# A change to a kernel

A Trainium2 kernel in Tile. Each change is traced through the code before it is run; then its result is given, and at the end why.

## The inputs

From the reference program:

~~~python
D_MODEL = 1024
BATCH = 1
SEQ = 2048
DEPTH = 1
GRID_W = 64
CTX_LEN = 256
N_MIXERS = 4
N_MOD = 6
EPS = 1e-6
FFN_HIDDEN = -(-8 * D_MODEL // (3 * 256)) * 256
GLA_HEADS = 4
GLA_QK = D_MODEL // 2
GLA_VD = D_MODEL
GLA_DK = GLA_QK // GLA_HEADS
GLA_DV = GLA_VD // GLA_HEADS
GLA_RANK = 16
GLA_GATE_NORM = 16.0
GLA_CHUNK = 64
GLA_IN = 2 * GLA_QK + GLA_VD + D_MODEL + 2 * GLA_RANK
HY_SHORT = 3
HY_BANDS = 16
HY_EMB = 1 + 2 * HY_BANDS
HY_FILTER_DIM = 64
HY_DECAY_TARGET = 1e-2
HY_FAST_DECAY = 0.3
HY_SLOW_DECAY = 1.5
ML_HEADS = 4
ML_INNER = 2 * D_MODEL
ML_DH = ML_INNER // ML_HEADS
ML_BLOCK = 4
ML_NBLOCKS = ML_INNER // ML_BLOCK
ML_CONV = 3
ML_CHUNK = 64
S5_GROUP = 16
S5_GROUPS = D_MODEL // S5_GROUP
S5_STATE = 64
S5_DT_MIN = 1e-3
S5_DT_MAX = 1e-1
N_GLA = (DEPTH + 3) // N_MIXERS
N_HY = (DEPTH + 2) // N_MIXERS
N_ML = (DEPTH + 1) // N_MIXERS
N_S5 = DEPTH // N_MIXERS
kernel_name = 'hybrid_gla_hyena_mlstm_s5_trunk'
~~~

The reference program's inputs, by name, type and shape:

~~~text
x: float32 [1, 2048, 1024]
c: float32 [1, 1024]
ctx: float32 [1, 256, 1024]
c_ctx: float32 [1024]
mod_w: float32 [1, 1024, 6144]
mod_b: float32 [1, 6144]
norm_g: float32 [1, 4, 1024]
ffn_w_in: float32 [1, 1024, 5632]
ffn_w_out: float32 [1, 2816, 1024]
gla_w_in: float32 [1, 1024, 3104]
gla_w_gate: float32 [1, 2, 16, 512]
gla_b_gate: float32 [1, 2, 512]
gla_norm_g: float32 [1, 256]
gla_w_out: float32 [1, 1024, 1024]
hy_w_in: float32 [0, 1024, 3072]
hy_conv_w: float32 [0, 3, 3072]
hy_conv_b: float32 [0, 3072]
hy_f_w1: float32 [0, 33, 64]
hy_f_b1: float32 [0, 64]
hy_f_w2: float32 [0, 64, 64]
hy_f_b2: float32 [0, 64]
hy_f_w3: float32 [0, 64, 2048]
hy_f_freq: float32 [0, 64]
hy_f_bias: float32 [0, 1024]
hy_w_out: float32 [0, 1024, 1024]
ml_w_in: float32 [0, 1024, 4096]
ml_conv_w: float32 [0, 3, 2048]
ml_conv_b: float32 [0, 2048]
ml_w_q: float32 [0, 512, 4, 4]
ml_w_k: float32 [0, 512, 4, 4]
ml_w_v: float32 [0, 512, 4, 4]
ml_w_gates: float32 [0, 2, 6144, 8]
ml_b_gates: float32 [0, 2, 8]
ml_norm_g: float32 [0, 2048]
ml_skip: float32 [0, 2048]
ml_w_out: float32 [0, 2048, 1024]
s5_lam_re: float32 [0, 2, 64, 64]
s5_lam_im: float32 [0, 2, 64, 64]
s5_log_dt: float32 [0, 2, 64]
s5_b_re: float32 [0, 64, 64, 16]
s5_b_im: float32 [0, 64, 64, 16]
s5_c_re: float32 [0, 64, 16, 64]
s5_c_im: float32 [0, 64, 16, 64]
s5_d: float32 [0, 1024]
s5_w_glu: float32 [0, 1024, 2048]
~~~

## The kernel

This version passes the check below. Parts that the changes do not touch are left out, as marked.

~~~python
from contextlib import ExitStack
import concourse.bass as bass
from concourse import mybir
from concourse.masks import make_identity
from concourse._compat import with_exitstack
F32 = mybir.dt.float32
F32R = mybir.dt.float32r
I32 = mybir.dt.int32
AF = mybir.ActivationFunctionType
ALU = mybir.AluOpType
PSUM = bass.MemoryType.PSUM
DRAM = bass.MemoryType.DRAM
D = 1024
S = 2048
SC = 256
F = 2816
H = 4
DK = 128
DV = 256
EPS = 1e-6
KT = D // 128
GT = 512
NG = S // GT
NC_ = S // 128
FT = F // 128
NFP = FT // 2
# ... lines 27 to 33 stand in the diff
    cst = ctx.enter_context(tc.tile_pool(name="cst", bufs=1))
    dram = ctx.enter_context(tc.tile_pool(name="dram", bufs=1, space=DRAM))
# ... lines 36 to 42 stand in the diff
    l1_d = [dram.tile([128, D], F32, name=f"l1_d{c}") for c in range(NC_)]
    op_d = [dram.tile([128, D], F32, name=f"op_d{c}") for c in range(NC_)]
    ub_d = [dram.tile([128, D], F32, name=f"ub_d{c}") for c in range(NC_)]
    qb_d = [dram.tile([128, H, 128], F32, name=f"qb_d{c}") for c in range(NC_)]
    ident = cst.tile([128, 128], F32, name="ident")
    make_identity(nc, ident)
    col = cst.tile([128, 100], F32, name="col")
    sync.dma_start(out=col, in_=cols)
    ones = cst.tile([128, 128], F32, name="ones")
    nc.gpsimd.memset(ones, 1.0)
    nhalf = cst.tile([128, 4], F32, name="nhalf")
    nc.gpsimd.memset(nhalf, -0.5)
    mcol = cst.tile([128, 3, 3, KT], F32, name="mcol")
    A_d = [dram.tile([1, D], F32, name=f"A_d{j}") for j in range(2)]
    lnDb = cst.tile([128, NC_ + 2, H, 2], F32, name="lnDb")
    fb = cst.tile([128, NC_, H], F32, name="fb")
    pT = ExitStack()
    tbp = pT.enter_context(tc.tile_pool(name="tbp", bufs=1))
    Tb = tbp.tile([128, H, DV], F32, name="Tb")
    def split(src, hi, lo, e_hi="act"):
        if e_hi == "act":
            nc.scalar.copy(out=hi, in_=src)
        else:
            nc.vector.tensor_copy(out=hi, in_=src)
        nc.vector.tensor_sub(out=lo, in0=src, in1=hi.bitcast(F32))
    def rstd_of(pool, ss, n, width, tag):
        m = pool.tile([128, n], F32, name="m" + tag, tag="m" + tag, bufs=3)
        nc.gpsimd.tensor_scalar(out=m, in0=ss, scalar1=1.0 / width, scalar2=EPS, op0=ALU.mult, op1=ALU.add)
        rs = pool.tile([128, n], F32, name="r" + tag, tag="r" + tag, bufs=3)
        nc.gpsimd.tensor_tensor(out=rs, in0=m, in1=nhalf[:, 0:n], op=ALU.pow)
        return rs
    def mm3(ps, ahi, alo, bhi, blo, start, stop):
        nc.tensor.matmul(out=ps, lhsT=ahi, rhs=bhi, start=start, stop=False)
        nc.tensor.matmul(out=ps, lhsT=ahi, rhs=blo, start=False, stop=False)
        nc.tensor.matmul(out=ps, lhsT=alo, rhs=bhi, start=False, stop=stop)
    def norm_tile(pool, src, rtag):
# ... lines 79 to 81 left out
        rs = rstd_of(pool, ss, 1, float(D), rtag)
        nc.vector.tensor_scalar_mul(out=junk, in0=src, scalar1=rs[:, 0:1])
        return junk
    def transp_mod(psp, ptag, nb, xhs, k, dst, sc, sh):
        n = len(xhs)
        tp = psp.tile([128, 512], F32, name="tp", tag=ptag, bufs=nb)
        for t in range(n):
            nc.tensor.transpose(out=tp[:, 128 * t:128 * t + 128], in_=xhs[t][:, 128 * k:128 * k + 128], identity=ident)
        nc.scalar.activation(out=dst, in_=tp[:, 0:128 * n], func=AF.Identity, scale=sc, bias=sh)
    p1 = ExitStack()
    p1t = ExitStack()
    hk = p1t.enter_context(tc.tile_pool(name="hk", bufs=2, side="right"))
    wp = p1t.enter_context(tc.tile_pool(name="wp", bufs=2, side="right"))
    c1 = p1.enter_context(tc.tile_pool(name="c1", bufs=1))
    hp = p1.enter_context(tc.tile_pool(name="hp", bufs=2))
    def norm_rows(src, nt):
        xhs = []
        for t in range(nt):
            xt = hp.tile([128, D], F32, name="xt", tag="xt", bufs=2)
            sync.dma_start(out=xt, in_=src[128 * t:128 * t + 128, :])
            xhs.append(norm_tile(hp, xt, "a"))
        return xhs
# ... lines 104 to 111 left out
    with tc.tile_pool(name="pro", bufs=1) as pro, tc.tile_pool(name="prop", bufs=1, space=PSUM) as prop:
        pm = [prop.tile([128, 512], F32, name=f"pm{n}") for n in range(3)]
        macc = [pro.tile([128, 512], F32, name=f"macc{a}") for a in range(2)]
        for k in range(KT):
# ... lines 116 to 118 left out
            for n in range(3):
                nc.tensor.matmul(out=pm[n][0:2, :], lhsT=siluT[:, k, :], rhs=mw[:, 512 * n:512 * n + 512],
                                 start=(k == 0), stop=(k == KT - 1))
            for a in range(2):
                if k == 0:
                    nc.vector.tensor_scalar_mul(out=macc[a], in0=mw[:, 1536:2048], scalar1=silu[:, a, 0:1])
                else:
                    nc.vector.scalar_tensor_tensor(out=macc[a], in0=mw[:, 1536:2048], scalar=silu[:, a, k:k + 1], in1=macc[a],
                                                   op0=ALU.mult, op1=ALU.add)
            if k == 4:
                xh_ctx = norm_rows(cx, SC // 128)
        mrow = pro.tile([2, 1536], F32, name="mrow")
        for n in range(3):
            nc.scalar.copy(out=mrow[:, 512 * n:512 * n + 512], in_=pm[n][0:2, :])
        pmc = prop.tile([128, 16, 2], F32, name="pmc")
        pmd = prop.tile([128, 2, 4, 2], F32, name="pmd")
        for n in range(12):
            nc.tensor.transpose(out=pmc[:, n, :], in_=mrow[:, 128 * n:128 * n + 128], identity=ident[0:2, 0:2])
        for a in range(2):
            for n in range(4):
                nc.tensor.matmul(out=pmd[:, a, n, :], lhsT=macc[a][:, 128 * n:128 * n + 128], rhs=ones[:, 0:2], start=True, stop=True)
        for a in range(2):
            nc.vector.tensor_add(out=mcol[:, a, 0, :], in0=pmc[:, 0:8, a], in1=col[:, 16:24])
            nc.vector.tensor_add(out=mcol[:, a, 1, 0:4], in0=pmc[:, 8:12, a], in1=col[:, 24:28])
            nc.vector.tensor_add(out=mcol[:, a, 1, 4:8], in0=pmd[:, a, :, 0], in1=col[:, 28:32])
            nc.vector.scalar_tensor_tensor(out=mcol[:, a, 1, :], in0=mcol[:, a, 1, :], scalar=1.0, in1=col[:, 64:72],
                                           op0=ALU.add, op1=ALU.mult)
    gp = p1.enter_context(tc.tile_pool(name="gp", bufs=1, reuse_waits="tile"))
    ps1 = p1t.enter_context(tc.tile_pool(name="ps1", bufs=1, space=PSUM, reuse_waits="tile"))
    psg = p1.enter_context(tc.tile_pool(name="psg", bufs=1, space=PSUM, reuse_waits="tile", side="right"))
    mask = [c1.tile([128, 128], I32, name=f"mask{z}") for z in range(2)]
    rst = c1.tile([128, 4, 129], F32, name="rst")
    gcs = c1.tile([128, 4, 129], F32, name="gcs")
    nc.gpsimd.memset(rst, 1.0)
# ... lines 153 to 163 stand in the diff
        for z in range(2):
            nc.vector.tensor_copy(out=mask[z], in_=ctf[:, 128 * z:128 * z + 128])
        for z in range(2):
            t1 = hp.tile([128, D], F32, name="t1", tag="xt", bufs=2)
            sync.dma_start(out=t1[:, 0:512], in_=wgate[z])
            nc.vector.tensor_copy(out=wg[z], in_=t1[:, 0:512])
            nc.vector.tensor_sub(out=t1[:, 0:512], in0=t1[:, 0:512], in1=wg[z].bitcast(F32))
            nc.vector.tensor_scalar_mul(out=t1[:, 0:512], in0=t1[:, 0:512], scalar1=col[:, 99:100])
            nc.vector.scalar_tensor_tensor(out=wg[z], in0=wg[z].bitcast(F32), scalar=col[:, 98:99], in1=t1[:, 0:512],
                                           op0=ALU.mult, op1=ALU.add)
    def make_h(xhs, nt, a):
        hi = [hk.tile([128, GT], F32R, name="hhi", tag="hhi", bufs=10) for k in range(KT)]
        lo = [hk.tile([128, GT], F32R, name="hlo", tag="hlo", bufs=10) for k in range(KT)]
# ... lines 177 to 205 stand in the diff
    def evac(dst, src):
        ev[0] += 1
        if ev[0] % 2:
            nc.scalar.copy(out=dst, in_=src)
# ... lines 210 to 276 stand in the diff
        return psg.tile(shape, F32, name=name, tag="ga", bufs=4)
    def gates(g, cp, z):
        d = pairs.setdefault((g, cp), {})
        if z in d:
            return
        i = 1 if g == NG else g % 2
        gc = NC_ if g == NG else 4 * g + 2 * cp
# ... lines 284 to 287 left out
        for hh in range(2):
            pre = gtile([128, 2, 256], "pre")
            for h2 in range(2):
                h = 2 * hh + h2
                nc.tensor.matmul(out=pre[:, h2, :], lhsT=wg[z][:, 128 * h:128 * h + 128],
                                 rhs=glrS[i][:, 256 * cp:256 * cp + 256], start=True, stop=True)
# ... lines 294 to 296 left out
            nc.scalar.activation(out=ab, in_=ab, func=AF.Exp, scale=-1.0)
            nc.scalar.activation(out=ab, in_=ab, func=AF.Ln, bias=1.0)
            nc.vector.scalar_tensor_tensor(out=gcs[:, :, 1:129], in0=pre, scalar=0.0, in1=ab,
                                           op0=ALU.min, op1=ALU.subtract)
            nc.vector.tensor_tensor_scan(out=flat(cs[:, 4 * hh:4 * hh + 4, :]), data0=flat(rst), data1=flat(gcs),
                                         initial=0.0, op0=ALU.mult, op1=ALU.add)
        mid = gp.tile([128, 2 * H, 1], F32, name="mid", tag="mid", bufs=2)
        nc.vector.tensor_scalar_mul(out=mid, in0=cs[:, :, 64:65], scalar1=1.0 / 16)
        nc.vector.scalar_tensor_tensor(out=cs, in0=cs, scalar=1.0 / 16, in1=mid.to_broadcast([128, 2 * H, 129]),
                                       op0=ALU.mult, op1=ALU.subtract)
        lnD = (d["lnDf"] if z == 0 else lnDb[:, gc:gc + 2]).rearrange("p c h j -> p h c j")
# ... lines 308 to 315 left out
    def gla_stages(g, i, c, first):
        is_ctx = g == NG
        gc = (NC_ + c) if is_ctx else 4 * g + c
# ... lines 319 to 340 left out
        def s1():
            e["ks"], e["qs"] = [], []
            for z in range(2):
# ... lines 344 to 346 left out
                B, sg = e["cs"][z][:, :, 1 - z:129 - z], (1.0, -1.0)[z]
# ... lines 348 to 371 left out
        def s2():
# ... lines 373 to 377 left out
                        nc.tensor.matmul(out=sc[:, h, :], lhsT=e["ks"][z][:, h, :], rhs=e["qs"][z][:, h, :], start=True, stop=True)
# ... lines 379 to 386 left out
                    nc.tensor.transpose(out=kt[:, h, :], in_=e["ks"][z][:, h, :], identity=ident)
# ... lines 388 to 391 left out
            if not is_ctx:
# ... lines 393 to 396 left out
                e["ts"] = gp.tile([128, H, DV], F32, name="ts", tag="ts", bufs=1)
                for h in range(H):
                    nc.scalar.activation(out=e["ts"][:, h, :], in_=Tf[:, h, :], func=AF.Copy, scale=e["fz"][:, h:h + 1])
        def s3():
            vhi, vlo = e["vhi"], e["vlo"]
            for z in range(2):
# ... lines 403 to 407 left out
                for hh in range(2):
# ... lines 409 to 414 left out
                    if z == 0:
# ... lines 416 to 418 left out
                            nc.vector.tensor_add(out=Tf[:, hs, :], in0=e["ts"][:, hs, :], in1=U)
                        else:
                            for h2 in range(2):
                                h = 2 * hh + h2
                                nc.vector.scalar_tensor_tensor(out=Tf[:, h, :], in0=Tf[:, h, :], scalar=e["fz"][:, h:h + 1],
                                                               in1=U[:, h2, :], op0=ALU.mult, op1=ALU.add)
                    elif is_ctx and c == 0:
                        nc.scalar.copy(out=Tb[:, hs, :], in_=U)
                    elif is_ctx:
                        nc.scalar.copy(out=ub[:, hs, :], in_=U)
                    else:
                        for h2 in range(2):
                            h = 2 * hh + h2
                            nc.scalar.activation(out=ub[:, h, :], in_=U[:, h2, :], func=AF.Copy, scale=fb[:, gc - 1, h:h + 1])
                if z == 1:
                    if is_ctx and c == 1:
                        fx = gp.tile([128, H], F32, name="fx", tag="fx", bufs=1)
                        nc.vector.tensor_add(out=fx, in0=lnDb[:, NC_ + 1, :, 1], in1=lnDb[:, NC_, :, 0])
                        nc.scalar.activation(out=fx, in_=fx, func=AF.Exp)
                        for h in range(H):
                            nc.vector.scalar_tensor_tensor(out=Tb[:, h, :], in0=ub[:, h, :], scalar=fx[:, h:h + 1],
                                                           in1=Tb[:, h, :], op0=ALU.mult, op1=ALU.add)
                    elif not is_ctx:
                        st.dma_start(out=ub_d[gc], in_=ub.rearrange("p h v -> p (h v)"))
            if is_ctx:
                return
            osb = gp.tile([128, H, DV], F32, name="osb", tag="osb", bufs=1)
            for hh in range(2):
                o = gtile([128, 2, DV], "o")
                for h2 in range(2):
                    h = 2 * hh + h2
                    vs = slice(DV * h, DV * h + DV)
                    mm3(o[:, h2, :], e["phi"][:, h, :], e["plo"][:, h, :], vhi[:, vs], vlo[:, vs], True, False)
                    nc.tensor.matmul(out=o[:, h2, :], lhsT=e["qs"][0][:, h, :], rhs=e["ts"][:, h, :], start=False, stop=True)
                nc.scalar.copy(out=osb[:, 2 * hh:2 * hh + 2, :], in_=o)
# ... lines 454 to 479 stand in the diff
        st8 = {}
        def accum(sg, k0):
            if k0 == 0:
                st8[sg] = mp.tile([128, D], F32, name="acc", tag="acc", bufs=1)
            acc = st8[sg]
            for k in range(k0, k0 + 1):
                mw = mp.tile([128, D], F32, name="xt", tag="xt", bufs=2)
                sync.dma_start(out=mw, in_=modw[128 * k:128 * k + 128, D * sg:D * sg + D])
                if k == 0:
                    nc.vector.tensor_scalar_mul(out=acc, in0=mw, scalar1=silu[:, 0, 0:1])
                else:
                    nc.vector.scalar_tensor_tensor(out=acc, in0=mw, scalar=silu[:, 0, k:k + 1], in1=acc,
                                                   op0=ALU.mult, op1=ALU.add)
        def finish(sg):
            acc = st8[sg]
            if sg in (2, 5):
                j = 0 if sg == 2 else 1
# ... lines 497 to 503 stand in the diff
                sync.dma_start(out=b2, in_=rows[2 * j + 1:2 * j + 2, :].to_broadcast([128, D]))
# ... lines 505 to 511 stand in the diff
                if sg == 4:
                    nc.vector.scalar_tensor_tensor(out=mcol[:, 2, 1, :], in0=mcol[:, 2, 1, :], scalar=1.0,
# ... lines 514 to 530 stand in the diff
    gaps = (2, 2, 1, 1)
    LAST_AT = 12
    mu = []
    for g in range(NG):
        h = hn[0]
        pu = proj_units(g, h, GT)
# ... lines 537 to 539 left out
        if g + 1 < NG:
            for t in range(4):
                extra[17 + t] = lambda t=t: xh_n.extend(norm_rows(x[GT * (g + 1) + 128 * t:GT * (g + 1) + 128 * t + 128, :], 1))
        if g == 1:
            mu = mod_units()
        wait = 0
        is_last = g == NG - 1
        if is_last:
            tail = pu[-3:]
            pu = pu[:-3]
        for i, u in enumerate(pu):
            u()
            if not is_last and i + 1 == nq:
                for c in range(4):
# ... lines 554 to 561 stand in the diff
                        stages.pop(0)()
                    for f in slots.get(i + 1 - LAST_AT, ()):
                        f()
                elif stages:
                    stages.pop(0)()
            else:
                wait -= 1
                if stages and wait <= 0:
                    ph = (len(stages) - 1) % 4
                    stages.pop(0)()
                    wait = gaps[3 - ph]
            if g == NG - 2 and i + 1 == len(pu):
                slots = {}
                for c in range(4):
                    for z, f in enumerate(gla_stages(g + 1, (g + 1) % 2, c, False)):
                        slots.setdefault(2 * c + z, []).append(f)
        if g + 1 < NG:
            hn[0] = make_h(xh_n, 4, 0)
    p1.close()
    last_exp = last["exp"]
    p2 = ExitStack()
    p2t = ExitStack()
    sp = p2.enter_context(tc.tile_pool(name="sp", bufs=2, reuse_waits="tile"))
    c2 = p2.enter_context(tc.tile_pool(name="c2", bufs=1, reuse_waits="tile"))
    ps2 = p2t.enter_context(tc.tile_pool(name="ps2", bufs=1, space=PSUM, reuse_waits="tile", side="right"))
    wo = {}
    def load_wo(ks, pool, spool):
        for k in ks:
            wo[k] = [pool.tile([128, D], F32R, name=f"wo_{n}{k}") for n in ("hi", "lo")]
# ... lines 591 to 610 stand in the diff
                sync.dma_start(out=ub.rearrange("p h v -> p (h v)"), in_=ub_d[gc])
            qb = sp.tile([128, H, 128], F32, name="qb2", tag="qb2", bufs=3)
            sync.dma_start(out=qb, in_=qb_d[gc])
# ... lines 614 to 621 stand in the diff
                    nc.scalar.activation(out=E[0][:, h, :], in_=Tb[:, h, :], func=AF.Copy, scale=fb[:, gc, h:h + 1])
            e["q"], e["s"] = qb, E[0]
            if gc:
                nxt = sp.tile([128, H, DV], F32, name="E", tag="E", bufs=3)
                for h in range(H):
                    nc.vector.scalar_tensor_tensor(out=nxt[:, h, :], in0=E[0][:, h, :], scalar=fb[:, gc - 1, h:h + 1],
                                                   in1=ub[:, h, :], op0=ALU.mult, op1=ALU.add)
                E[0] = nxt
        def b1():
            op = e["op"]
            ss = sp.tile([128, H], F32, name="ssh", tag="ssh", bufs=3)
            on = sp.tile([128, H, DV], F32, name="on", tag="on", bufs=2)
            for hh in range(2):
                o = ps2.tile([128, 2, DV], F32, name="o2", tag="pa", bufs=4)
                for h2 in range(2):
                    h = 2 * hh + h2
                    nc.tensor.matmul(out=o[:, h2, :], lhsT=e["q"][:, h, :], rhs=e["s"][:, h, :], start=True, stop=True)
                hs = slice(2 * hh, 2 * hh + 2)
                nc.vector.tensor_add(out=op[:, hs, :], in0=o, in1=op[:, hs, :])
                for h2 in range(2):
                    h = 2 * hh + h2
# ... lines 643 to 671 stand in the diff
                e["y"] = sq.tile([128, D], F32, name="y2", tag="y2", bufs=2)
                e["ss2"] = sq.tile([128, 2], F32, name="ss2", tag="ss2", bufs=2)
                e["py"] = []
            ns = slice(512 * n, 512 * n + 512)
            py = ps2y.tile([128, 512], F32, name="py", tag="py", bufs=4)
            for k in range(KT):
                mm3(py, ohi[:, k, :], olo[:, k, :], wo[k][0][:, ns], wo[k][1][:, ns], k == 0, k == KT - 1)
            nc.scalar.activation(out=e["y"][:, ns], in_=py, func=AF.Square, accum_out=e["ss2"][:, n:n + 1])
            e["py"].append(py)
        def b4(xhs):
            y, ss2, pys = e["y"], e["ss2"], e["py"]
            xt = sq.tile([128, D], F32, name="xt2", tag="xt2", bufs=2)
            sync.dma_start(out=xt, in_=x[128 * gc:128 * gc + 128, :])
            sst = sq.tile([128, 1], F32, name="sst", tag="sst", bufs=2)
            nc.gpsimd.tensor_tensor(out=sst, in0=ss2[:, 0:1], in1=ss2[:, 1:2], op=ALU.add)
            rs = rstd_of(sq, sst, 1, float(D), "y")
            for n in range(2):
                ns = slice(512 * n, 512 * n + 512)
                nc.vector.scalar_tensor_tensor(out=y[:, ns], in0=pys[n], scalar=rs[:, 0:1], in1=A2[:, ns],
                                               op0=ALU.mult, op1=ALU.mult)
# ... lines 692 to 698 stand in the diff
        def hmod(k):
            hf = sq.tile([128, GT], F32, name="hf2", tag="hf2", bufs=4)
            transp_mod(ps2, "pa", 4, xhs, k, hf, mcol[:, 2, 1, k:k + 1], mcol[:, 2, 0, k:k + 1])
            return hf
        def first(k):
            st.dma_start(out=Td[P1 if k < 4 else P2][k % 4], in_=hmod(k))
        def second(k):
            eng = nc.gpsimd if g else nc.vector
            bl = sq.tile([128, D], F32, name="bl", tag="xt2", bufs=2)
            b11, b21 = bl[:, 0:GT], bl[:, GT:D]
# ... lines 709 to 711 left out
            st.dma_start(out=Td[P3][k], in_=b22)
            def comb(i, out, x, y):
                eng.tensor_tensor(out=out, in0=x, in1=y, op=ALU.subtract)
                st.dma_start(out=Td[i][k], in_=out)
            comb(P5, b11, b12, b11)
            comb(P7, b12, b22, b12)
            t2 = sq.tile([128, GT], F32, name="t2", tag="hf2", bufs=4)
            comb(P6, t2, b22, b11)
            comb(P4, b21, b21, t2)
        if n1:
            return [lambda k=k: first(k) for k in range(KT)]
        return [lambda k=k: second(k) for k in range(4)]
    order = list(range(NC_ - 1, -1, -1))
    bk = [back(gc) for gc in order]
    with tc.issue_after(last_exp):
# ... lines 727 to 744 stand in the diff
    c2b = p2.enter_context(tc.tile_pool(name="c2b", bufs=1, reuse_waits="tile", side="right"))
    ps2y = p2.enter_context(tc.tile_pool(name="ps2y", bufs=1, space=PSUM, reuse_waits="tile"))
# ... lines 747 to 753 stand in the diff
        bk[i][3](0)
        if i + 1 < NC_:
            bk[i + 1][2]()
        if i + 2 < NC_:
            bk[i + 2][1]()
        bk[i][3](1)
        if i + 3 < NC_:
            bk[i + 3][0]()
        for _ in range(3 if gc // 4 % 2 == 0 else 2):
            if pend:
                pend.pop(0)()
        bk[i][4](xhs[gc // 4])
        if gc % 4 == 0:
            pend += h2_units(gc // 4, xhs[gc // 4][::-1])
# ... lines 768 to 780 left out
    def load_T(p, i):
        pool = hL if i in (P1, P2, P6) else hR
        t = pool.tile([128, 4, 2, GT], F32R, name=f"T{i}", tag=f"T{i}", bufs=1)
        for k in range(4):
            raw = t[:, k, 1, :].bitcast(F32)
# ... lines 786 to 807 left out
    class Feat:
# ... lines 809 to 836 left out
        def product(self, i):
            src = self.block(i)
# ... lines 839 to 854 left out
            for k in range(4):
                ks = slice(128 * k, 128 * k + 128)
# ... lines 857 to 916 left out
    rA = p4.enter_context(tc.tile_pool(name="rA", bufs=1, reuse_waits="tile"))
    y4 = p4.enter_context(tc.tile_pool(name="y4", bufs=1, reuse_waits="tile"))
    rC = p4.enter_context(tc.tile_pool(name="rC", bufs=1, reuse_waits="tile"))
    ps4 = {"W": p4.enter_context(tc.tile_pool(name="ps4", bufs=1, space=PSUM, reuse_waits="tile")),
           "X": p4.enter_context(tc.tile_pool(name="ps4x", bufs=1, space=PSUM, reuse_waits="tile", side="right"))}
    count = {"ar": 0, "wr": 0}
    def slot(tag):
        i = count[tag] % 14
        count[tag] += 1
        pool, sfx, nb = (rA, "", 5) if i < 5 else (rC, "2", 9)
# ... lines 927 to 929 left out
    def ring(tag, src):
        t = slot(tag)
        raw = t[:, 1, :].bitcast(F32)
        sync.dma_start(out=raw, in_=src)
        nc.scalar.copy(out=t[:, 0, :], in_=raw)
        nc.vector.tensor_sub(out=t[:, 1, :], in0=raw, in1=t[:, 0, :].bitcast(F32))
        return t
    def w2_block(i, fp):
        if i not in (P1, P2, P3):
            return ring("wr", W_d[i][fp])
        half, nn = {P1: (0, 0), P2: (1, 0), P3: (1, 1)}[i]
        raw = rA.tile([128, 512], F32, name="wraw", tag="wraw", bufs=4)
        sync.dma_start(out=raw, in_=w2[fp + NFP * half, :, 512 * nn:512 * nn + 512])
        t = slot("wr")
        nc.scalar.copy(out=t[:, 0, :], in_=raw)
# ... lines 945 to 952 left out
    def finish(y, ss, gc):
        l1 = y4.tile([128, D], F32, name="l14", tag="l14", bufs=2)
        sync.dma_start(out=l1, in_=l1_d[gc])
        nc.gpsimd.tensor_tensor(out=ss[:, 2:3], in0=ss[:, 0:1], in1=ss[:, 1:2], op=ALU.add)
        rs = rstd_of(y4, ss[:, 2:3], 1, float(D), "z")
        nc.vector.scalar_tensor_tensor(out=y, in0=y, scalar=rs[:, 0:1], in1=l1, op0=ALU.mult, op1=ALU.add)
        st.dma_start(out=out[128 * gc:128 * gc + 128, :], in_=y)
    def out_group(p, tx, tw, last):
        lo, hi = slice(0, 512), slice(512, 1024)
# ... lines 962 to 967 left out
        for i in CHAIN:
# ... lines 969 to 976 left out
            def post(j):
# ... lines 978 to 980 left out
                elif i == P2:
                    nc.vector.tensor_add(out=y0[j][:, lo], in0=y0[j][:, lo], in1=ps)
                    square(y0[j], 0, s0[j], y0[j][:, lo])
                    scale5(y0[j], 0, y0[j][:, lo])
                elif i == P6:
                    nc.scalar.copy(out=y1[j][:, lo], in_=ps)
                elif i == P7:
                    nc.scalar.copy(out=y1[j][:, hi], in_=ps)
                elif i == P5:
                    nc.vector.tensor_add(out=y1[j][:, hi], in0=y1[j][:, hi], in1=ps)
                    square(y1[j], 1, s1[j], y1[j][:, hi])
                    scale5(y1[j], 1, y1[j][:, hi])
                elif i == P4:
                    nc.vector.tensor_add(out=y1[j][:, lo], in0=y1[j][:, lo], in1=ps)
                    square(y1[j], 0, s1[j], y1[j][:, lo])
                    scale5(y1[j], 0, y1[j][:, lo])
                    finish(y1[j], s1[j], 4 * (2 * p) + j)
                else:
                    square(y0[j], 1, s0[j], ps)
                    scale5(y0[j], 1, ps)
                    finish(y0[j], s0[j], 4 * (2 * p + 1) + j)
# ... lines 1002 to 1008 left out
                for fp in range(NFP):
                    a, w = ring("ar", S_d[p][i][fp]), w2_block(i, fp)
                    for j in range(4):
                        mm(j, fp, a, w)
                        if fp == NFP - 1:
                            post(j)
# ... lines 1015 to 1021 stand in the diff
    a = {}
    a["x"] = np.ascontiguousarray(i["x"][0])
    a["cx"] = np.ascontiguousarray(i["ctx"][0])
    a["modw"] = np.ascontiguousarray(i["mod_w"][0])
    mb = i["mod_b"][0]
    ng = i["norm_g"][0]
    sel = np.zeros((2, 128), f)
# ... lines 1029 to 1031 left out
    a["cols"] = np.ascontiguousarray(np.concatenate(
        [i["c"][0].reshape(8, 128), i["c_ctx"].reshape(8, 128), mb.reshape(48, 128), ng.reshape(32, 128),
         i["gla_norm_g"][0].reshape(2, 128), sel], axis=0).T)
    a["rows"] = np.ascontiguousarray(np.stack([mb[2 * D:3 * D], ng[1], mb[5 * D:6 * D], ng[3]]))
    t = np.arange(128)
    tp = t[:, None]
    cs = np.zeros((128, 256), f)
    cs[:, 0:128] = -(tp <= t[None]).astype(f)
    cs[:, 128:256] = -(tp >= t[None]).astype(f)
    a["consts"] = cs
    w = i["gla_w_in"][0]
# ... lines 1043 to 1053 stand in the diff
            wg[z, 32 * r + 16 * z:32 * r + 16 * z + 16] = i["gla_w_gate"][0, z]
        wg[z, 96] = i["gla_b_gate"][0, z]
        wg[z, 97] = i["gla_b_gate"][0, z]
    a["wgate"] = wg
    a["wout"] = np.ascontiguousarray(i["gla_w_out"][0])
    w1 = i["ffn_w_in"][0]
    a["w1"] = np.ascontiguousarray(np.stack([colp(w1[:, 0:F]), colp(w1[:, F:])], axis=1).reshape(2 * FT, 128, 1024))
    a["w2"] = np.ascontiguousarray(i["ffn_w_out"][0].reshape(FT, 128, D))
    return a
def kernel(**inputs):
    import numpy as np
# ... lines 1065 to 1067 left out
    inputs = {n: np.asarray(v) for n, v in inputs.items()}
    arrays = _layout(inputs)
    nc = bacc.Bacc("TRN2", target_bir_lowering=False, num_devices=1)
    args = [nc.dram_tensor(n, arrays[n].shape, mybir.dt.from_np(arrays[n].dtype), kind="ExternalInput").ap()
            for n in _ORDER]
    args.append(nc.dram_tensor("out_0_dram", (S, D), F32, kind="ExternalOutput").ap())
    with tile.TileContext(nc) as tc:
        trunk(tc, *args)
    r = run_bass_kernel_spmd(nc, [arrays], core_ids=[0])
    return r.results[0]["out_0_dram"].reshape(1, S, D)
~~~

## The check

Each version is built for the chip and then run in the instruction-level simulator with its race detector on. The run must end, and the outputs must be finite and agree with the reference within bounds. A version can fail by a data race, a semaphore race, a deadlock, NaN or inf, wrong values, a read of memory that it has not written, or a refusal by the build. The simulator fills memory that was never written with NaN and refuses most reads of bytes that still belong to an earlier tile. Tile gives a tile its slot at its first write; tiles of one tag take their slots in the order in which the code first writes them, while other ready work may be reordered; a deadlock over slots is found when the kernel is built. The race detector takes semaphore waits and drains, with what follows from them, as order. Queue order serves between TensorE's matmuls and transposes, except in the row-tile case below; on another engine it does not order a compute instruction's write after an earlier compute instruction's read, whatever the distance. It also counts as data races, when nothing orders them, two engines on one PSUM bank and 32-partition quadrant, reads included; two matmuls from different row tiles of one tiling mode into one bank and quadrant; and two Pool instructions in which different Q7 cores both read or both write the same 16 partitions, the cores being counted from each operand's start partition. A wait on an engine's compute instruction covers its earlier compute instructions. Most reads of SBUF or PSUM bytes last written under another tensor's name are refused, padding included.

## Change 1, to the kernel above

~~~diff
--- before.py
+++ after.py
@@ -27,7 +27,7 @@
 P1, P2, P3, P4, P5, P6, P7 = range(7)
 CHAIN = (P1, P2, P6, P7, P5, P4, P3)
 @with_exitstack
-def trunk(ctx, tc, x, cx, modw, cols, rows, consts, wqkr, wv, wvg, wgate, wout, w1, w2, out):
+def trunk(ctx, tc, x, cx, modw, cols, rows, consts, wqk, wvr, wgl, wgate, wout, w1, w2, out):
     nc = tc.nc
     sync = nc.sync
     st = nc.sync
@@ -36,7 +36,7 @@
     q_d = [dram.tile([H, 128, GT], F32, name=f"q_d{g}") for g in range(NG)]
     k_d = [dram.tile([H, 128, GT], F32, name=f"k_d{g}") for g in range(NG + 1)]
     v_d = [dram.tile([4, 128, D], F32, name=f"v_d{g}") for g in range(NG + 1)]
-    r_d = [dram.tile([KT, 128, GT], F32, name=f"r_d{g}") for g in range(NG)]
+    r_d = [dram.tile([128, D], F32, name=f"r_d{c}") for c in range(NC_)]
     T_d = [[dram.tile([4, 128, GT], F32, name=f"T_d{p}{i}") for i in range(7)] for p in range(2)]
     S_d = [[dram.tile([NFP, 128, GT], F32, name=f"S_d{p}{i}") for i in range(7)] for p in range(2)]
     W_d = [dram.tile([NFP, 128, 512], F32, name=f"W_d{i}") for i in range(7)]
@@ -153,11 +153,18 @@
     nc.gpsimd.memset(rst[:, :, 0:1], 0.0)
     nc.gpsimd.memset(gcs[:, :, 0:1], 0.0)
     Tf = gp.tile([128, H, DV], F32, name="Tf")
-    glt = [c1.tile([128, 128], F32R, name=f"glt{i}") for i in range(4)]
-    for i in range(4):
-        nc.vector.tensor_copy(out=glt[i][:, 96:128], in_=ones[:, 0:32])
+    wgs = c1.tile([128, KT, 64], F32R, name="wgs")
     glrS = [c1.tile([128, GT], F32R, name=f"glrS{i}") for i in range(2)]
+    for i in range(2):
+        nc.vector.tensor_copy(out=glrS[i][96:128, :].rearrange("p (a t) -> p a t", a=4),
+                              in_=ones[96:128, :].unsqueeze(1).to_broadcast([32, 4, 128]))
     wg = [c1.tile([128, 512], F32R, name=f"wg{z}") for z in range(2)]
+    def load_wgl():
+        t1 = hp.tile([128, D], F32, name="t1", tag="xt", bufs=2)
+        sync.dma_start(out=t1[:, 0:256], in_=wgl)
+        raw = t1[:, 0:256].rearrange("p (k c) -> p k c", k=KT)
+        nc.vector.tensor_copy(out=wgs[:, :, 0:32], in_=raw)
+        nc.vector.tensor_sub(out=wgs[:, :, 32:64], in0=raw, in1=wgs[:, :, 0:32].bitcast(F32))
     def load_consts():
         ctf = hp.tile([128, D], F32, name="ctf", tag="xt", bufs=2)
         sync.dma_start(out=ctf[:, 0:256], in_=consts)
@@ -177,29 +184,14 @@
         n = 128 * nt
         for k in range(KT):
             hf = hp.tile([128, GT], F32, name="hf", tag="hf", bufs=2)
-            transp_mod(ps1, "tp", 2, xhs, k, hf[:, 0:n], mcol[:, a, 1, k:k + 1], mcol[:, a, 0, k:k + 1])
+            transp_mod(ps1, "pj", 4, xhs, k, hf[:, 0:n], mcol[:, a, 1, k:k + 1], mcol[:, a, 0, k:k + 1])
             split(hf[:, 0:n], hi[k][:, 0:n], lo[k][:, 0:n], "dve")
         return hi, lo
-    def load_vg(src):
-        w = wp.tile([128, 4, 288], F32, name="wfg", tag="wf", bufs=2)
+    def load_w(src):
+        w = wp.tile([128, D], F32, name="wf", tag="wf", bufs=2)
         sync.dma_start(out=w, in_=src)
-        hi = wp.tile([128, 4, 320], F32R, name="whig", tag="whi", bufs=3)
-        lo = wp.tile([128, 4, 256], F32R, name="wlog", tag="wlo", bufs=3)
-        nc.scalar.copy(out=hi[:, :, 0:288], in_=w)
-        nc.vector.tensor_sub(out=lo, in0=w[:, :, 0:256], in1=hi[:, :, 0:256].bitcast(F32))
-        nc.vector.tensor_sub(out=hi[:, :, 288:320], in0=w[:, :, 256:288], in1=hi[:, :, 256:288].bitcast(F32))
-        return hi, lo
-    def load_w(src, tag, wpool, width=1024):
-        nb = 5 if tag else 3
-        if wpool is wp:
-            w = wpool.tile([128, 1152], F32, name="wf", tag="wf", bufs=2)[:, 0:width]
-            sync.dma_start(out=w, in_=src)
-            hi = wpool.tile([128, 1280], F32R, name="whi", tag="whi", bufs=3)[:, 0:width]
-        else:
-            w = wpool.tile([128, width], F32, name="wf" + tag, tag="wf" + tag, bufs=2)
-            sync.dma_start(out=w, in_=src)
-            hi = wpool.tile([128, width], F32R, name="whi" + tag, tag="whi" + tag, bufs=nb)
-        lo = wpool.tile([128, width], F32R, name="wlo" + tag, tag="wlo" + tag, bufs=nb)
+        hi = wp.tile([128, D], F32R, name="whi", tag="whi", bufs=3)
+        lo = wp.tile([128, D], F32R, name="wlo", tag="wlo", bufs=3)
         split(w, hi, lo)
         return hi, lo
     ev = [0]
@@ -210,67 +202,49 @@
         else:
             nc.vector.tensor_copy(out=dst, in_=src)
     def col_proj(src, h, n, dst):
-        whi, wlo = load_w(src, "", wp)
-        ps = ps1.tile([128, 512], F32, name="pj", tag="pj", bufs=2)
+        whi, wlo = load_w(src)
+        ps = ps1.tile([128, 512], F32, name="pj", tag="pj", bufs=4)
         for k in range(KT):
             mm3(ps[:, 0:n], whi[:, 128 * k:128 * k + 128], wlo[:, 128 * k:128 * k + 128], h[0][k][:, 0:n], h[1][k][:, 0:n],
                 k == 0, k == KT - 1)
-        sb = hk.tile([128, GT], F32, name="stg", tag="stg", bufs=2)
+        sb = hk.tile([128, GT], F32, name="stg", tag="stg", bufs=4)
         evac(sb[:, 0:n], ps[:, 0:n])
         st.dma_start(out=dst, in_=sb[:, 0:n])
-    def proj_v(h, g, dq, tp, cache):
-        if dq not in cache or g == NG - 1:
-            cache[dq] = [load_w(wv[dq, kh], "", wp) for kh in range(2)]
-        pieces = cache[dq]
-        ps = ps1.tile([128, 2, 256], F32, name="pj", tag="pj", bufs=2)
-        for t2 in range(2):
-            t = 2 * tp + t2
-            for k in range(KT):
-                whi, wlo = pieces[k // 4]
-                ks = slice(256 * (k % 4), 256 * (k % 4) + 256)
-                mm3(ps[:, t2, :], h[0][k][:, 128 * t:128 * t + 128], h[1][k][:, 128 * t:128 * t + 128],
-                    whi[:, ks], wlo[:, ks], k == 0, k == KT - 1)
-        sb = hk.tile([128, 2, 256], F32, name="stg", tag="stg", bufs=2)
-        evac(sb, ps)
-        for t2 in range(2):
-            st.dma_start(out=v_d[g][2 * tp + t2, :, 256 * dq:256 * dq + 256], in_=sb[:, t2, :])
-        if dq == 1:
-            while turns:
-                turns.pop(0)()
-    turns = []
-    def proj_vg(h, g, tp, cache):
-        if 0 not in cache or g == NG - 1:
-            cache[0] = [load_vg(wvg[kh]) for kh in range(2)]
-        pieces = cache[0]
+    held = [False]
+    def token_units(g, h, c, tiles, dst):
+        ps = []
+        step = 1 if len(tiles) == 4 else 2
+        def unit(p0):
+            held[0] = p0 + step < 4
+            if p0 == 0:
+                ps.extend(ps1.tile([128, 512], F32, name="pj", tag="pj", bufs=4) for t in tiles)
+            for p in range(p0, p0 + step):
+                whi, wlo = load_w(wvr[c, p])
+                for j, t in enumerate(tiles):
+                    for k2 in range(2):
+                        k, ks, ts = 2 * p + k2, slice(512 * k2, 512 * k2 + 512), slice(128 * t, 128 * t + 128)
+                        mm3(ps[j], h[0][k][:, ts], h[1][k][:, ts], whi[:, ks], wlo[:, ks], k == 0, k == KT - 1)
+                    if p == 3:
+                        sb = hk.tile([128, GT], F32, name="stg", tag="stg", bufs=4)
+                        evac(sb, ps[j])
+                        st.dma_start(out=dst(t), in_=sb)
+        return [lambda p0=p0: unit(p0) for p0 in range(0, 4, step)]
+    def glr_unit(g, h, n):
         i = 1 if g == NG else g % 2
-        sb = hk.tile([128, 2, 256], F32, name="stg", tag="stg", bufs=2)
-        for t2 in range(2):
-            t = 2 * tp + t2
-            ps = ps1.tile([128, 512], F32, name="pj", tag="pj", bufs=2)
-            for k in range(KT):
-                whi, wlo = pieces[k // 4]
-                hhi = h[0][k][:, 128 * t:128 * t + 128]
-                hlo = h[1][k][:, 128 * t:128 * t + 128]
-                ops = [(320, hhi, whi), (256, hhi, wlo), (288, hlo, whi)]
-                if k == KT - 1:
-                    ops = ops[1:] + ops[:1]
-                for j, (n, a, w) in enumerate(ops):
-                    nc.tensor.matmul(out=ps[:, 0:n], lhsT=a, rhs=w[:, k % 4, 0:n], start=(k == 0 and j == 0),
-                                     stop=(k == KT - 1 and j == 2))
-            evac(sb[:, t2, :], ps[:, 0:256])
-            gs = hk.tile([128, 32], F32, name="gs", tag="gs", bufs=2)
-            nc.vector.tensor_copy(out=gs, in_=ps[:, 288:320])
-            nc.vector.tensor_add(out=gs, in0=ps[:, 256:288], in1=gs)
-            nc.vector.tensor_copy(out=glt[2 * (tp % 2) + t2][:, 0:32], in_=gs)
-            nc.vector.tensor_copy(out=glt[2 * (tp % 2) + t2][:, 64:96], in_=gs)
-            nc.vector.tensor_sub(out=glt[2 * (tp % 2) + t2][:, 32:64], in0=gs, in1=glt[2 * (tp % 2) + t2][:, 0:32].bitcast(F32))
-            st.dma_start(out=v_d[g][t, :, 0:256], in_=sb[:, t2, :])
-        def turn():
-            tps = ps1.tile([128, 512], F32, name="tpg", tag="tp", bufs=2)
-            for t2 in range(2):
-                nc.tensor.transpose(out=tps[:, 128 * t2:128 * t2 + 128], in_=glt[2 * (tp % 2) + t2].bitcast(F32), identity=ident)
-            nc.vector.tensor_copy(out=glrS[i][:, 256 * tp:256 * tp + 256], in_=tps[:, 0:256])
-        turns.append(turn)
+        ps = ps1.tile([128, 512], F32, name="pj", tag="pj", bufs=4)
+        for k in range(KT):
+            nc.tensor.matmul(out=ps[0:64, 0:n], lhsT=wgs[:, k, :], rhs=h[0][k][:, 0:n], start=k == 0, stop=False,
+                             skip_group_check=True)
+            nc.tensor.matmul(out=ps[0:32, 0:n], lhsT=wgs[:, k, 0:32], rhs=h[1][k][:, 0:n], start=False, stop=k == KT - 1,
+                             skip_group_check=True)
+        g2, m, c = (hk.tile([128, GT], F32, name=x, tag="stg", bufs=4) for x in ("g2", "gm", "gc"))
+        nc.scalar.copy(out=g2[0:64, 0:n], in_=ps[0:64, 0:n])
+        for j in range(3):
+            sync.dma_start(out=m[32 * j:32 * j + 32, 0:n], in_=g2[0:32, 0:n])
+            sync.dma_start(out=c[32 * j:32 * j + 32, 0:n], in_=g2[32:64, 0:n])
+        nc.vector.tensor_add(out=m[0:96, 0:n], in0=m[0:96, 0:n], in1=c[0:96, 0:n])
+        nc.vector.tensor_copy(out=glrS[i][0:96, 0:n], in_=m[0:96, 0:n])
+        nc.vector.tensor_sub(out=glrS[i][32:64, 0:n], in0=m[32:64, 0:n], in1=glrS[i][32:64, 0:n].bitcast(F32))
     prev = {"lnDf": None}
     pair, pairs = {}, {}
     def gtile(shape, name):
@@ -454,26 +428,26 @@
             st.dma_start(out=op_d[gc], in_=osb.rearrange("p h v -> p (h v)"))
         return [s0, s1, s2, s3]
     def proj_units(g, h, n):
-        u = []
-        cache = {}
-        for hd in range(H):
-            u.append(lambda hd=hd: col_proj(wqkr[4 + hd], h, n, k_d[g][hd][:, 0:n]))
-        uq = [lambda hd=hd: col_proj(wqkr[hd], h, n, q_d[g][hd]) for hd in range(H)]
+        nt = n // 128
+        half = lambda c: slice(512 * (c % 2), 512 * (c % 2) + 512)
+        def v_units(c, tiles):
+            return token_units(g, h, c, tiles, lambda t: v_d[g][t, :, half(c)])
+        def r_units(c, tiles):
+            return token_units(g, h, c, tiles, lambda t: r_d[4 * g + t][:, half(c)])
+        u = [lambda hd=hd: col_proj(wqk[4 + hd], h, n, k_d[g][hd][:, 0:n]) for hd in range(H)]
+        uq = [lambda hd=hd: col_proj(wqk[hd], h, n, q_d[g][hd]) for hd in range(H)]
         if g == NG - 1:
             u += uq
-            for tp in range(2):
-                for dq in range(4):
-                    u.append(lambda dq=dq, tp=tp: proj_v(h, g, dq, tp, cache) if dq else proj_vg(h, g, tp, cache))
+            v = [w for tp in range(2) for c in range(2) for w in v_units(c, (2 * tp, 2 * tp + 1))]
+            r = [w for tp in (1, 0) for c in (2, 3) for w in r_units(c, (2 * tp, 2 * tp + 1))]
         else:
-            for dq in range(4):
-                for tp in range(n // 256):
-                    u.append(lambda dq=dq, tp=tp: proj_v(h, g, dq, tp, cache) if dq else proj_vg(h, g, tp, cache))
-            if g != NG:
-                u += uq
-        if g != NG:
-            for j in range(KT):
-                u.append(lambda j=j: col_proj(wqkr[8 + j], h, GT, r_d[g][j]))
-        return u
+            v = [w for c in range(2) for w in v_units(c, range(nt))]
+            r = [w for c in (2, 3) for w in r_units(c, range(nt))] if g != NG else []
+        v0 = v[0]
+        v[0] = lambda: (glr_unit(g, h, n), v0())
+        if g == NG - 1:
+            return u + v + r
+        return u + v + uq + r if g != NG else u + v
     def mod_units():
         mp = hp
         us = []
@@ -497,7 +471,7 @@
                 b1 = mp.tile([128, D], F32, name="xt", tag="xt", bufs=2)
                 sync.dma_start(out=b1, in_=rows[2 * j:2 * j + 1, :].to_broadcast([128, D]))
                 for n in range(2):
-                    ps = ps1.tile([128, 512], F32, name="pj", tag="pj", bufs=2)
+                    ps = ps1.tile([128, 512], F32, name="pj", tag="pj", bufs=4)
                     nc.tensor.matmul(out=ps, lhsT=ones, rhs=acc[:, 512 * n:512 * n + 512], start=True, stop=True)
                     nc.vector.tensor_add(out=b1[:, 512 * n:512 * n + 512], in0=ps, in1=b1[:, 512 * n:512 * n + 512])
                 b2 = mp.tile([128, D], F32, name="xt", tag="xt", bufs=2)
@@ -505,7 +479,7 @@
                 nc.vector.tensor_mul(out=b1, in0=b1, in1=b2)
                 st.dma_start(out=A_d[j], in_=b1[0:1, :])
             else:
-                ps = ps1.tile([128, KT, 2], F32, name="pj", tag="pj", bufs=2)
+                ps = ps1.tile([128, KT, 2], F32, name="pj", tag="pj", bufs=4)
                 for k in range(KT):
                     nc.tensor.matmul(out=ps[:, k, :], lhsT=acc[:, 128 * k:128 * k + 128], rhs=ones[:, 0:2], start=True, stop=True)
                 nc.vector.tensor_add(out=mcol[:, 2, sg - 3, :], in0=ps[:, :, 0], in1=col[:, 16 + 8 * sg:24 + 8 * sg])
@@ -514,17 +488,19 @@
                                                    in1=col[:, 80:88], op0=ALU.add, op1=ALU.mult)
         for sg in (2, 3, 4, 5):
             for k0 in range(KT):
-                us.append(lambda sg=sg, k0=k0: accum(sg, k0))
-            us.append(lambda sg=sg: finish(sg))
+                us.append((False, lambda sg=sg, k0=k0: accum(sg, k0)))
+            us.append((True, lambda sg=sg: finish(sg)))
         return us
     h = make_h(xh_ctx, SC // 128, 1)
     pu = proj_units(NG, h, SC)
     for i, u in enumerate(pu):
+        if i == 0:
+            load_wgl()
         if i == 6:
-            hn = [make_h(norm_rows(x[0:GT, :], 4), 4, 0)]
-        if i == 6:
+            xh0 = norm_rows(x[0:GT, :], 4)
             load_consts()
         u()
+    hn = [make_h(xh0, 4, 0)]
     stages = []
     for c in range(2):
         stages += gla_stages(NG, 1, c, c == 0)
@@ -554,8 +530,8 @@
                     stages += gla_stages(g, g % 2, c, False)
             if i in extra:
                 extra[i]()
-            if mu and i >= 1:
-                mu.pop(0)()
+            if mu and i >= 1 and not (mu[0][0] and held[0]):
+                mu.pop(0)[1]()
             if is_last:
                 if i + 1 >= LAST_AT:
                     while stages:
@@ -591,20 +567,18 @@
         for k in ks:
             w = spool.tile([128, D], F32, name="wof", tag="xt2", bufs=2)
             sync.dma_start(out=w, in_=wout[128 * k:128 * k + 128, :])
-            split(w, *wo[k])
+            g = col[:, 96 + k % 2:97 + k % 2]
+            nc.scalar.activation(out=wo[k][0], in_=w, func=AF.Copy, scale=g)
+            nc.vector.scalar_tensor_tensor(out=wo[k][1], in0=w, scalar=g, in1=wo[k][0].bitcast(F32),
+                                           op0=ALU.mult, op1=ALU.subtract)
     E = {}
     def back(gc):
         e = {}
-        def rload(zs=(0, 1)):
-            if "rt" not in e:
-                e["rt"] = sp.tile([128, KT, 128], F32, name="rt", tag="rt", bufs=3)
-            rt = e["rt"]
-            src = r_d[gc // 4][:, :, 128 * (gc % 4):128 * (gc % 4) + 128].rearrange("k p t -> p k t")
-            ks = slice(4 * zs[0], 4 * zs[-1] + 4)
-            sync.dma_start(out=rt[:, ks, :], in_=src[:, ks, :])
-            if len(zs) == 1:
-                with tc.issue_after(last_exp):
-                    nc.scalar.activation(out=rt[:, ks, :], in_=rt[:, ks, :], func=AF.Silu)
+        def silu_r():
+            e["rt"] = sp.tile([128, H, DV], F32, name="rt", tag="rt", bufs=3)
+            sync.dma_start(out=e["rt"].rearrange("p h v -> p (h v)"), in_=r_d[gc])
+            with tc.issue_after(last_exp):
+                nc.scalar.activation(out=e["rt"], in_=e["rt"], func=AF.Silu)
         def b0():
             if gc:
                 ub = sp.tile([128, H, DV], F32, name="ub2", tag="ub2", bufs=2)
@@ -614,8 +588,7 @@
             op = sp.tile([128, H, DV], F32, name="op2", tag="op2", bufs=3)
             sync.dma_start(out=op.rearrange("p h v -> p (h v)"), in_=op_d[gc])
             e["op"] = op
-            if gc < NC_ - 2:
-                rload()
+            silu_r()
             if gc == NC_ - 1:
                 E[0] = sp.tile([128, H, DV], F32, name="E", tag="E", bufs=3)
                 for h in range(H):
@@ -643,29 +616,23 @@
                     nc.scalar.activation(out=on[:, h, :], in_=op[:, h, :], func=AF.Square, accum_out=ss[:, h:h + 1])
             rs = rstd_of(sp, ss, H, float(DV), "h")
             for h in range(H):
-                nc.vector.tensor_scalar_mul(out=on[:, h, :], in0=op[:, h, :], scalar1=rs[:, h:h + 1])
+                nc.vector.scalar_tensor_tensor(out=on[:, h, :], in0=op[:, h, :], scalar=rs[:, h:h + 1], in1=e["rt"][:, h, :],
+                                               op0=ALU.mult, op1=ALU.mult)
             e["on"] = on
-            if gc < NC_ - 2:
-                nc.scalar.activation(out=e["rt"], in_=e["rt"], func=AF.Silu)
         def mk_o():
             p = c2 if gc % 2 else c2b
             e["o"] = [p.tile([128, KT, 128], F32R, name=n, tag=n, bufs=1) for n in ("ohi", "olo")]
-        def b2(zs=(0, 1)):
-            on, rt = e["on"], e["rt"]
-            if "o" not in e:
-                mk_o()
+        def b2():
+            on = e["on"]
+            mk_o()
             ohi, olo = e["o"]
-            for kh in zs:
+            for kh in range(2):
                 ks = slice(4 * kh, 4 * kh + 4)
                 tp = ps2.tile([128, 4, 128], F32, name="tp2", tag="pa", bufs=4)
                 for k4 in range(4):
                     k = 4 * kh + k4
                     nc.tensor.transpose(out=tp[:, k4, :], in_=on[:, k // 2, 128 * (k % 2):128 * (k % 2) + 128], identity=ident)
-                for j in range(2):
-                    nc.vector.scalar_tensor_tensor(out=rt[:, 4 * kh + j:4 * kh + 4:2, :], in0=tp[:, j:4:2, :],
-                                                   scalar=col[:, 96 + j:97 + j], in1=rt[:, 4 * kh + j:4 * kh + 4:2, :],
-                                                   op0=ALU.mult, op1=ALU.mult)
-                split(rt[:, ks, :], ohi[:, ks, :], olo[:, ks, :], "dve")
+                split(tp, ohi[:, ks, :], olo[:, ks, :])
         def b3(n):
             ohi, olo = e["o"]
             if n == 0:
@@ -692,7 +659,7 @@
             (nc.vector if gc == 0 else nc.gpsimd).tensor_tensor(out=y, in0=y, in1=xt, op=ALU.add)
             st.dma_start(out=l1_d[gc], in_=y)
             xhs.append(norm_tile(sq, y, "b"))
-        return [b0, b1, b2, b3, b4, rload]
+        return [b0, b1, b2, b3, b4]
     def h2_units(g, xhs):
         p, n1 = divmod(g, 2)
         Td = T_d[p]
@@ -727,18 +694,12 @@
         nc.scalar.preload_act_table_set("silu_and_others")
     bk[0][0]()
     load_wo(range(0, 4), c2, c2)
-    bk[0][5]((0,))
     tail[0]()
     bk[0][1]()
     bk[1][0]()
-    bk[1][5]((0,))
     tail[1]()
-    bk[0][2]((0,))
     bk[1][1]()
-    for u in tail[2:]:
-        u()
-    bk[0][5]((1,))
-    bk[1][5]((1,))
+    tail[2]()
     bk[2][0]()
     p1t.close()
     sq = p2t.enter_context(tc.tile_pool(name="sq", bufs=2, reuse_waits="tile", side="right"))
@@ -747,7 +708,7 @@
     load_wo(range(4, KT), c2b, sq)
     A2 = sq.tile([128, D], F32, name="A2", tag="A2", bufs=1)
     sync.dma_start(out=A2, in_=A_d[0].to_broadcast([128, D]))
-    bk[0][2]((1,))
+    bk[0][2]()
     pend = []
     xhs = {g: [] for g in range(NG)}
     for i, gc in enumerate(order):
@@ -1015,7 +976,7 @@
     out_group(1, "X", "W", False)
     out_group(0, "W", "X", True)
     p4.close()
-_ORDER = ["x", "cx", "modw", "cols", "rows", "consts", "wqkr", "wv", "wvg", "wgate", "wout", "w1", "w2"]
+_ORDER = ["x", "cx", "modw", "cols", "rows", "consts", "wqk", "wvr", "wgl", "wgate", "wout", "w1", "w2"]
 def _layout(i):
     import numpy as np
     f = np.float32
@@ -1043,11 +1004,10 @@
     def colp(m):
         n = m.shape[1] // 128
         return m.reshape(8, 128, n, 128).transpose(2, 1, 0, 3).reshape(n, 128, 1024)
-    a["wqkr"] = np.ascontiguousarray(np.concatenate([colp(w[:, 0:1024]), colp(w[:, 2048:3072])], axis=0))
-    a["wv"] = np.ascontiguousarray(
-        w[:, 1024:2048].reshape(2, 4, 128, 4, 256).transpose(3, 0, 2, 1, 4).reshape(4, 2, 128, 1024))
-    gl = w[:, 3072:3104].reshape(2, 4, 128, 32).transpose(0, 2, 1, 3)
-    a["wvg"] = np.ascontiguousarray(np.concatenate([a["wv"][0].reshape(2, 128, 4, 256), gl], axis=3))
+    a["wqk"] = np.ascontiguousarray(colp(w[:, 0:1024]))
+    a["wvr"] = np.ascontiguousarray(
+        w[:, 1024:3072].reshape(4, 2, 128, 4, 512).transpose(3, 0, 2, 1, 4).reshape(4, 4, 128, 1024))
+    a["wgl"] = np.ascontiguousarray(w[:, 3072:3104].reshape(8, 128, 32).transpose(1, 0, 2).reshape(128, 256))
     wg = np.zeros((2, 128, 512), f)
     for z in range(2):
         for r in range(3):
~~~

### Trace

1. Inventory, in diff order.
- Arguments: `wqkr, wv, wvg` become `wqk, wvr, wgl`.
- `r_d`: now 16 DRAM tiles [128, D], token-major.
- Setup: `glt` goes. `wgs` [128, 8, 64] comes, with ones in rows 96:128 of both `glrS`, and `load_wgl`.
- `make_h`: its transposes move from tag "tp" to "pj" (4 banks).
- `load_w`: one width. "stg" goes from 2 to 4 slots.
- `proj_v`/`proj_vg` give way to `token_units` and `glr_unit`.
- `proj_units`: new order. `mod_units` returns pairs gated by `held`.
- Context loop: `make_h` for group 0 moves after it.
- `load_wo` folds in the norm gain. `silu_r`, `b1`, `b2` and the tail order change.
- Layouts: `wqk`, `wvr`, `wgl`.

2. Layouts. `wvr` is `reshape(4, 2, 128, 4, 512).transpose(3, 0, 2, 1, 4)`, so [c, p] holds rows (2p+k2)·128+partition at column 512·k2. `token_units` uses `k = 2 * p + k2` and `ks = slice(512 * k2, ...)`, which agree. c=0,1 are columns 1024:2048 (v); c=2,3 are 2048:3072 (r). `wgl` viewed as "p (k c)" gives [128, 8, 32]. `wqk` keeps q at 0..3 and k at 4..7. The data match.

3. PSUM space. Old `ps1` was tp 2 + pj 2; now pj is 4, and "ga" holds 4, making 8 banks. Each `pj` is 2 KiB. A leftover "tp" use of `ps1` would appear among unprinted lines; none is printed.

4. Can four held `pj` tiles deadlock? For g<3, `tiles` has 4 entries and all four banks are held over four units. Within those units `load_w` and matmuls run, and in the last one `evac` and a store for each tile. Between them run `extra` (`norm_rows`, no printed PSUM), GLA stages (`gtile` in `psg`) and `mu`. `accum` uses no PSUM; `finish` does, and `not (mu[0][0] and held[0])` stops it. After p0=3, `held[0] = 4 < 4` is False. First trip: `glr_unit` takes one bank, then v0's fourth tile waits for its ACT copy, which needs only the glr matmuls traced earlier. `make_h` runs after all units. In the context loop the old `make_h` at i=6 is now after the loop. No cycle appears.

5. Unit counts, since the schedule uses indices. Context: 4 k + 2·2 = 8, so i==6 exists and `xh0` is set. g=0..2: 4+8+4+8 = 24, as before (4+8+4+8). The definition of `nq` is left out; the q units still end at index 15. g=3: 8 + 8 v + 8 r = 24, less 3 for the tail = 21. With `LAST_AT = 12`, stages for c=0 start after i=11, where v for tp=0 (units 8..11) is complete; c=2 starts at i+1=16, where tp=1 (12..15) is complete. The last slot is 9, at i+1=21, the last trip. All v rows are written in code before being read.

6. `mu`: 36 entries; g=1 and g=2 offer 23 trips each, and blocked finishes cost at most 3 each. At most 48 trips are needed, and g=3 offers 20 more. All are used up in order.

7. glr arithmetic. The first matmul `ps[0:64]` with `start=k == 0` clears quadrants 0 and 1 and sets their bits. The second, `ps[0:32]`, accumulates on quadrant 0. Rows 0:32 give whi·(hhi+hlo), rows 32:64 give wlo·hhi. The skill's PSUM page says the clear covers the quadrants written, so no partial sum is lost: later matmuls have start False. K=128 in both, so there is one row tile. `skip_group_check` covers the unequal start/stop regions by its name.

8. glr evacuation. ACT copies 64 rows to `g2`; DMAs copy [0:32] and [32:64] into `m` and `c` at 0, 32, 64. `tensor_add` reads only 0:96, all written; 96:128 stay unread. `glrS` gets hi in 0:32 and 64:96, m−hi in 32:64, ones in 96:128: the old transposed layout. `tensor_sub` has both inputs at partition 32. Three of four "stg" slots are in use, first written g2, m, c in code order; the next staging tile has a slot. The context writes columns 0:256 only, and its single `cp` reads 0:256.

9. Is `glrS[i]` overwritten before its gates read it? g=1 reuses the context's at unit 4; the context's 8 stages take about 12 of g=0's 24 units. g=3 reuses g=1's at unit 8; group 1's 16 stages, queued near unit 16 of g=1, drain in about 24 units, within g=2. Those reads precede in code, and Tile adds the wait.

10. `wgs`: `load_wgl` runs at i=0; first read is at unit 4. `ones` is memset far earlier. "xt" tiles are short-lived.

11. SBUF. `wp`: wf 9216→8192, whi 15360→12288, wlo unchanged, so −4096 bytes. "stg" +4096; "gs" gone. `glt` 4·512=2048 against `wgs` 8·64·4=2048. There is no growth.

12. Back pass. `wo` row block k is head k//2, half k%2, so `col[:, 96 + k % 2]` is the right gain; hi and lo both use w·g. `silu_r` loads `r_d[gc]`, token-major, matching [H, DV]. For gc=15, 14, r was written at tp=1, before the tail. The tail is tp=0: second half of c=2, then both halves of c=3. `bk[2][0]` (gc=13) follows `tail[2]`, so its rows are complete. Silu sits after `last_exp`, already traced.

13. Slots in the back pass. "rt" (3): bk0..bk2, then bk3 after `bk[2][1]`; b1 is now its last reader. "on" (2): bk0 and bk1, bk0's released by `bk[0][2]` before `bk[2][1]`. `mk_o` for gc=15 uses `c2`; gc=14 uses `c2b`, opened before the loop. `split(tp, ...)` has ACT read the bank, then DVE read it through `hi`, so the second waits on the first: no bank conflict.

14. Pools. The tail holds two `ps1` banks over `p1.close()`, but `ps1`, `hk`, `wp` are in `p1t`, closed after `tail[2]`. `ps2` takes the right side freed by `psg`.

15. Weighing: no fault found. The riskiest new access is the four-bank hold in `token_units`, closed by `not (mu[0][0] and held[0])` and the moved `make_h`. What remains is the unprinted stage bodies and the check's view of the glr group. The forecast is a pass.

Verdict before the run: it passes the check (chance of passing: 83 in 100).

### Result

The version passed the check. It also gave the right result on a Trainium2 chip.

## Why change 1 passed

A near version deadlocked:

~~~text
DeadlockException: Deadlock detected!
Tile hhi_746 (needed by I-785, InstTensorCopy from kernel.py::66) is waiting for a slot of tag 'hhi' (without tag= or offset=, a tile's tag is its name) of pool 'hk' (bufs=10); all of that tag's slots are held by hhi_382, hhi_383, hhi_384, hhi_385, hhi_386, hhi_387, hhi_388, hhi_389, hhi_744, hhi_745.
Tile hf_796 (needed by I-802, InstActivation from kernel.py::90) is waiting for a slot of tag 'hf' (without tag= or offset=, a tile's tag is its name) of pool 'hp' (bufs=2); all of that tag's slots are held by hf_778, hf_787.
[cut]
~~~

From that version to this one:

~~~diff
--- before.py
+++ after.py
@@ -495,11 +495,11 @@
     pu = proj_units(NG, h, SC)
     for i, u in enumerate(pu):
-        if i == 6:
-            hn = [make_h(norm_rows(x[0:GT, :], 4), 4, 0)]
         if i == 0:
             load_wgl()
         if i == 6:
+            xh0 = norm_rows(x[0:GT, :], 4)
             load_consts()
         u()
+    hn = [make_h(xh0, 4, 0)]
     stages = []
     for c in range(2):
~~~

The place that could break is `make_h` for group 0 while the context still needs its own `h`. The context has 8 units. Units 6 and 7 (v, c=1) read all eight context `hhi`/`hlo` tiles, and unit 6 takes new "pj" banks. The passing version calls `hn = [make_h(xh0, 4, 0)]` after the loop, so those units come first in the "pj" order and release the context tiles. Only `norm_rows` stays at `i == 6`.

The near version called `make_h` before `u()` at `i == 6`. Its message shows `hhi_382` to `hhi_389` (the context's eight) plus `hhi_744` and `hhi_745` filling 10 slots, the third split waiting for `hhi_746`, and `hf_796` waiting behind two held `hf` slots. The text is cut there. Likely the transposes of k=4 to 7 then hold all four "pj" banks, unit 6 cannot get one, and the context tiles are never released.

The kernel before the change made the same early call, but `transp_mod(ps1, "tp", 2, ...)` left "pj" to the units. The deciding rule is Tile's: tiles of one tag get slots in code order of first write. It comes from the stated check, and the message shows the full "hhi" and "hf" tags; the part that reaches "pj" is not printed.

The trace in hindsight. The forecast was right. Step 1 noted that the transposes now share "pj", and step 4 decided it: "the old `make_h` at i=6 is now after the loop". It did not count the 10 `hhi` slots against 8 context tiles plus 8 new ones, the shortage that the near version's message names; it rested on four-bank holds of g<3, while a context unit pair holds two. Steps 3, 5 and 9 leaned on left-out lines (other "tp" users, `nq`, the gate and stage bodies). The pass settles the acceptance of the glr group in step 7, the slot orders of steps 4 and 13, and the space sum of step 11. The chip run gave the right result as well.

To carry over. When a change moves one producer onto a PSUM tag that other units use, check that no call waiting for those units' tiles (here `make_h` needing `hhi` slots) stands before them in code, and count every ring in the chain.
